# A change to a kernel

A Trainium2 kernel in raw Bass. Each change is traced through the code before it is run; then its result is given, and at the end why.

## The inputs

From the reference program:

~~~python
D_MODEL = 1024
BATCH = 1
SEQ = 512
DEPTH = 1
DEC_BATCH = 1
DEC_SEQ = 64
PAST_LEN = 512
CHUNK = 64
Q_BLOCK = 128
EPS = 1e-6
GLA_HEADS = 4
GLA_DK = 32
GLA_DV = 64
GLA_GATE_RANK = 16
GLA_TAU = 16.0
POOL_WINDOWS = (2, 4, 8, 16)
POOL_GROUP = 64
POOL_WIDTH = 256
POOL_HIST = 15
DIFF_HEADS = 4
DIFF_DH = 64
DIFF_DV = 128
MEM_LEN = 256
MEM_HEADS = 4
MEM_DH = 128
N_GROUPS = 4
EXPERTS_PER_GROUP = 4
N_EXPERTS = 16
TOP_K = 2
EXPERT_HIDDEN = 512
GLA_QK = GLA_HEADS * GLA_DK
GLA_V = GLA_HEADS * GLA_DV
DIFF_QK = DIFF_HEADS * 2 * DIFF_DH
DIFF_V = DIFF_HEADS * DIFF_DV
MIX_WIDTH = GLA_V + POOL_WIDTH + DIFF_V
IN_SIZES = (GLA_QK, GLA_QK, GLA_V, GLA_V, GLA_GATE_RANK, POOL_WIDTH, DIFF_QK, DIFF_QK, DIFF_V)
IN_WIDTH = 2 * GLA_QK + 2 * GLA_V + GLA_GATE_RANK + POOL_WIDTH + 2 * DIFF_QK + DIFF_V
kernel_name = 'hybrid_stream_encoder_step'
~~~

The reference program's inputs, by name, type and shape:

~~~text
x_prompt: float32 [1, 512, 1024]
x_sample: float32 [1, 64, 1024]
mem_prompt: float32 [1, 256, 1024]
cache_diff_k: float32 [1, 1, 512, 4, 128]
cache_diff_v: float32 [1, 1, 512, 4, 128]
cache_mem_k: float32 [1, 1, 256, 4, 128]
cache_mem_v: float32 [1, 1, 256, 4, 128]
state_gla: float32 [1, 1, 4, 32, 64]
state_pool: float32 [1, 1, 15, 256]
norm_mix_g: float32 [1, 1024]
w_in: float32 [1, 1024, 2576]
w_gla_a2: float32 [1, 16, 128]
b_gla_a: float32 [1, 128]
gla_norm_g: float32 [1, 64]
pool_w: float32 [1, 4, 64, 64]
pool_scale: float32 [1, 256]
lambda_q1: float32 [1, 64]
lambda_k1: float32 [1, 64]
lambda_q2: float32 [1, 64]
lambda_k2: float32 [1, 64]
diff_norm_g: float32 [1, 128]
w_out: float32 [1, 1024, 1024]
norm_mem_g: float32 [1, 1024]
mem_norm_g: float32 [1, 1024]
w_mem_q: float32 [1, 1024, 512]
w_mem_kv: float32 [1, 1024, 1024]
w_mem_o: float32 [1, 512, 1024]
norm_ffn_g: float32 [1, 1024]
w_router_group: float32 [1, 1024, 4]
b_router_group: float32 [1, 4]
w_router_expert: float32 [1, 1024, 16]
b_router_expert: float32 [1, 16]
w_exp_gate: float32 [1, 16, 1024, 512]
w_exp_up: float32 [1, 16, 1024, 512]
w_exp_down: float32 [1, 16, 512, 1024]
final_norm_g: float32 [1024]
~~~

## The kernel

This version passes the check below. Parts that the changes do not touch are left out, as marked.

~~~python
import math
from contextlib import ExitStack
import concourse.bass as bass
from concourse import mybir
F32 = mybir.dt.float32
F32R = mybir.dt.float32r
BF16 = mybir.dt.bfloat16
I32 = mybir.dt.int32
ALU = mybir.AluOpType
ACT = mybir.ActivationFunctionType
AX = mybir.AxisListType
P = 128
D = 1024
KB = D // P
SEQ, DEC, PAST, MEM = 512, 64, 512, 256
TOK = SEQ + DEC
TILES = 5
ROWS = [P, P, P, P, DEC]
# ... lines 19 to 27 left out
GROUPS, PER, E = 4, 4, 16
HID = 512
EXP_CLAMP = 40.0
UNIT = 4 * 512
# ... lines 32 to 35 left out
EMPTY = 2047
# ... lines 37 to 50 left out
    seen, out, bank = {"A": 0, "V": 0}, {}, 1
    for n, (key, who, *named) in enumerate(plan):
        place = named[0] if named else 1 - bank
        bank = place if place < 2 else bank
# ... lines 55 to 59 left out
def projection_plan():
    plan = [(("G", t), row_reader(t), (0, 1, 2, 3, 0)[t]) for t in range(TILES)]
# ... lines 62 to 67 left out
    for t in range(TILES):
        beside = [(("w_out", c, t - 1), "V", 1) for c in range(2)] if t else [(("memv", i), "A", 1) for i in range(2)]
        plan += beside[:1] + [(("diff_o", t), "V", 0)] + beside[1:] if t == TILES - 1 else beside + [(("diff_o", t), "V", 0)]
    plan += [(("w_out", c, TILES - 1), "V", 1 - c) for c in range(2)]
    plan += [(("mem_q", 0), "A")]
    for t in range(TILES):
        plan += [(("mem_q", t + 1), row_reader(t + 1))] if t + 1 < TILES else []
        plan += [(("w_mem_o", 0, t - 1), "V")] if t else []
        plan += [(("w_mem_o", 1, t - 1), "V")] if t == TILES - 1 else []
        plan += [(("mem_o", t), "V")]
        plan += [(("w_mem_o", 1, t - 1), "V")] if t and t < TILES - 1 else []
# ... lines 79 to 85 stand in the diff
def transpose_plan():
    plan = [(("G", t), "V", 0) for t in range(TILES)]
    plan += [(("R", g), "A", 1 - g) for g in range(2)]
    plan += [(("U", t), "A", 1) for t in range(TILES)]
    plan += [(("K", t), "A", 1) for t in range(TILES)]
    plan += [(("kend", g), "V", g) for g in range(2)]
# ... lines 92 to 110 left out
    plan = []
# ... lines 112 to 119 left out
    plan = [(("gate",), "V")] + [(("kv", g), "V") for g in range(3)]
# ... lines 121 to 128 left out
PJ, TR, SC = numbered(projection_plan()), numbered(transpose_plan()), numbered(score_plan())
# ... lines 130 to 134 left out
def layer_program(nc, A, O):
    ctx = ExitStack()
    with ctx:
        def sem(name):
            return ctx.enter_context(nc.semaphore(name))
# ... lines 140 to 144 left out
        h3_rows = nc.dram_tensor("h3_rows", (TOK, D), F32).ap()
# ... lines 146 to 148 left out
        def at(name, off, shape, dt=F32):
            return nc.alloc_sbuf_tensor_at(name, shape, dt, offset=off)
        def put(name, shape, dt=F32):
            size = math.prod(shape[1:]) * (2 if dt == BF16 else 4)
            off, place[0] = place[0], place[0] + (size + 31) // 32 * 32
            return at(name, off, shape, dt)
# ... lines 155 to 157 left out
        ident = put("ident", [P, P])
# ... lines 159 to 165 left out
        before = put("before", [P, P], BF16)
        onesb = put("onesb", [P, P], BF16)
        eidx = put("eidx", [P, E])
        tokid = put("tokid", [P, 2, TILES, 2], I32)
        chosen = put("chosen", [P, TILES, E], BF16)
# ... lines 171 to 179 stand in the diff
        small = put("small", [P, 2])
        tiny = put("tiny", [P, 48])
        extra_i = put("extra_i", [1, MAX_EXTRA + 1], I32)
        idx_extra = put("idx_extra", [P, 2], I32)
# ... lines 184 to 205 left out
        R_H = region(16384)
# ... lines 207 to 213 left out
        scratch = at("scratch", R_H, [P, 4096])
        R_MG, R_Q, R_K = region(9216), region(9216), region(9216)
# ... lines 216 to 228 left out
        R_MK, R_MV = region(4096), region(4096)
# ... lines 230 to 236 left out
        R_F = region(52480)
# ... lines 238 to 251 left out
        S = at("S", R_S, [P, 9, GH * GV])
# ... lines 253 to 286 left out
        wh = [at(f"wh{i}", off, [P, UNIT], F32R) for i, off in enumerate(
            (R_MG, R_ROW, R_RING + 6 * 4 * UNIT, R_RING + 7 * 4 * UNIT))]
        wl = [at(f"wl{i}", off, [P, UNIT], F32R) for i, off in enumerate((R_Q, R_K, R_MV, R_F))]
        xgh = at("xgh", R_F + 8192, [P, 2, KB, P], F32R)
        y = at("y", R_F + 16384, [P, 2, D])
        xg = at("xg", R_F + 24576, [P, 2, D])
        xgl = at("xgl", R_F + 32768, [P, 2, KB, P], F32R)
# ... lines 294 to 305 left out
        pj = [pb("pj0"), pb("pj1")]
        tr = [pb("tr_v"), pb("tr_a")]
        sc = ctx.enter_context(nc.psum_tensor("scores", [P, 4 * 512], F32))
# ... lines 309 to 315 left out
        hot5, m5, k5 = scratch[:, 840:940], scratch[:, 940:965], scratch[:, 965:990]
        r160 = scratch[:, 664:824]
        r20 = [scratch[:, 100 + 20 * i:120 + 20 * i].rearrange("p (t n) -> p t n", t=TILES) for i in range(6)]
        r5 = [scratch[:, 220 + 5 * i:225 + 5 * i] for i in range(7)]
        r80 = [scratch[:, 260 + 80 * i:340 + 80 * i].rearrange("p (t n) -> p t n", t=TILES) for i in range(4)]
        rank4 = scratch[:, 590:594]
# ... lines 322 to 333 stand in the diff
        px = [sc[:, 0:512], sc[:, 512:1024]]
        py = [sc[:, 1024:1536], sc[:, 1536:2048]]
# ... lines 336 to 362 left out
        pj_full, pj_act, pj_dve = sem("pj_full"), sem("pj_act"), sem("pj_dve")
# ... lines 364 to 366 left out
        dve_step, act_step, pool_step = sem("dve_step"), sem("act_step"), sem("pool_step")
# ... lines 368 to 380 left out
        hi_done, lo_done, pe_unit = sem("hi_done"), sem("lo_done"), sem("pe_unit")
        xt_done, xh_done, xl_done = sem("xt_done"), sem("xh_done"), sem("xl_done")
        sg_done, h_done, ht_done, hh_done, hl_done = (sem(n) for n in ("sg_done", "h_done", "ht_done", "hh_done", "hl_done"))
        y_done, out_ready, last_sum, last_ready = sem("y_done"), sem("out_ready"), sem("last_sum"), sem("last_ready")
        xg_in, y_out = ([sem(n + "0"), sem(n + "1")] for n in ("xg_in", "y_out"))
        acc_in = [sem(f"acc_in{t}") for t in range(TILES)]
        out_stored, last_in, last_out = sem("out_stored"), sem("last_in"), sem("last_out")
# ... lines 388 to 393 stand in the diff
        END_ORDER = list(range(TILES + 2))
        RS = {k: n for n, k in enumerate(
# ... lines 396 to 423 left out
        def pj_read(eng, key):
            read_out(eng, PJ, pj_act, pj_dve, key)
# ... lines 426 to 462 left out
        def _(sp):
            def unit(n):
                return A["dense"][n, :, 0:4 * DENSE[n][3]]
            def dense_load(n):
                if n >= DRING:
                    sp.wait_ge(pj_full, PJ[UNIT_USER[n - DRING]][0] + 1)
# ... lines 469 to 502 left out
            sp.wait_ge(pj_full, PJ[("Q", 1)][0] + 1)
# ... lines 504 to 521 left out
            def load(n_slot, free, name, e, part):
                free()
                src = A[name][part, e if isinstance(e, int) else bass.ds(e, 1)]
# ... lines 525 to 527 left out
            def step_load(e, j, last=False):
                name, who, part = step_unit(j, last)
                n = 6 * e + j + 2
                def free():
# ... lines 532 to 538 stand in the diff
                            tr_read(sp, ("x2", TILES - 1, g))
                    else:
                        sp.wait_ge(lo_done, n - (RING - 1))
                load(n % RING, free, name, e + who, part)
            def acc_store(t):
                pj_read(sp, ("w_mem_o", 1, t))
                sp.dma_start(acc_rows[P * t:P * t + ROWS[t], :], x_tile(t)).then_inc(acc_out, 16)
            for n in range(2):
                load(n, lambda: sp.wait_ge(pj_full, PJ[("mem_q", 4)][0] + 1), "w_exp_gate", 0, n)
            for e in range(E):
                for j in range(4 if e == E - 1 else 6):
# ... lines 550 to 552 left out
                    if e == 0 and j == 4:
                        for t in range(3, TILES):
                            acc_store(t)
                        sp.dma_start(gfin[:, :], A["final_norm_g"].unsqueeze(0).to_broadcast([P, D])).then_inc(gfin_in, 16)
# ... lines 557 to 563 left out
            sp.wait_ge(lo_done, NMOE - 6)
# ... lines 565 to 572 left out
            with sp.If(rounds > 0):
                sp.wait_ge(out_stored, 16 * TILES)
                with sp.Fori(0, rounds) as i:
                    e = sp.value_load(extra_i[0:1, bass.ds(i, 1)], min_val=0, max_val=E - 1)
                    for k in range(6):
                        name, part = ("w_exp_gate", "w_exp_up", "w_exp_down")[k // 2], k % 2
                        load(k, lambda: sp.wait_ge(lo_done, NMOE + 6 * i + (k - 5)), name, e, part)
# ... lines 580 to 588 left out
        def _(pool):
            steps = [0]
            def link(ins):
                steps[0] += 1
                ins.then_inc(pool_step, 1)
                pool.wait_ge(pool_step, steps[0])
# ... lines 595 to 608 left out
            ready(pool.affine_select(out=before[:, :], in_=before[:, :], compare_op=ALU.is_ge, fill=0.0, base=-1,
                                     pattern=[[1, P]], channel_multiplier=-1))
            ready(pool.memset(onesb[:, :], 1.0))
            ready(pool.memset(neghalf[:, :], -0.5))
            link(pool.memset(own[:, :], 0.0))
            for h in range(GH - 1):
                link(pool.memset(own[GK * h:GK * (h + 1), GV * h:GV * (h + 1)], 1.0))
# ... lines 616 to 624 stand in the diff
                link(pool.memset(hide_q[DH * m:DH * m + 1, 0:CH], 1.0))
            ready(pool.memset(hide_k[:, :], -1e30))
            link(pool.memset(keep, 1.0))
# ... lines 628 to 667 left out
            for g, win in enumerate((win_a, win_b, win_a, win_b)):
# ... lines 669 to 671 left out
                pool.tensor_tensor(ext[rows, b, 16:W], win[rows, b, 16:W], ext[rows, b, 16:W], ALU.subtract)\
# ... lines 673 to 677 left out
            for key in list(RS)[6 + TILES:RS[("end", END_COLS[0])]]:
                root(key)
# ... lines 680 to 688 stand in the diff
            def scatter(b, idx):
                pool.indirect_dma_start(acc_rows, bass.IndirectOffsetOnAxis(ap=idx, axis=0), y[:, b, :], None,
# ... lines 691 to 697 stand in the diff
            pool.wait_ge(acc_out, 16 * TILES)
            for e in range(E - 2):
                pool.wait_ge(xt_done, 2 * e + 2)
                gather(e % 2, idx_sb[:, e + 2:e + 3])
# ... lines 702 to 704 left out
                scatter(e % 2, idx_sb[:, e:e + 1])
            def sums(dst, e, landed):
                pool.indirect_dma_start(dst, None, acc_rows, bass.IndirectOffsetOnAxis(ap=idx_sb[:, e:e + 1], axis=0),
                                        bounds_check=TOK - 1, oob_is_err=False).then_inc(landed, 16)
            def out_scatter(rows, rows_idx, dec_idx):
                pool.indirect_dma_start(O[0][0], bass.IndirectOffsetOnAxis(ap=rows_idx, axis=0), rows, None,
                                        bounds_check=SEQ - 1, oob_is_err=False).then_inc(last_out, 16)
                pool.indirect_dma_start(O[1][0], bass.IndirectOffsetOnAxis(ap=dec_idx, axis=0), rows, None,
                                        bounds_check=DEC - 1, oob_is_err=False).then_inc(last_out, 16)
# ... lines 714 to 729 left out
            with pool.If(rounds > 0):
                pool.wait_ge(table_empty, 16)
                pool.wait_ge(slots_ready, 1)
                for i in range(2):
                    for t in range(TILES):
                        r = ROWS[t]
                        pool.indirect_dma_start(slots, bass.IndirectOffsetOnAxis(ap=slot_i[0:r, i, t:t + 1], axis=0),
                                                tokid[0:r, i, t, :], None, bounds_check=SLOT_ROWS - 1,
                                                oob_is_err=False).then_inc(table_out, 16)
# ... lines 739 to 744 left out
                with pool.Fori(0, rounds) as i:
                    pool.wait_ge(xt_done, 2 * E + 2 * i)
# ... lines 747 to 764 left out
        def _(act):
            steps = [0]
            def link(ins):
                steps[0] += 1
                ins.then_inc(act_step, 1)
                act.wait_ge(act_step, steps[0])
            def split_hi(e, b, j):
                n = 6 * e + j + 2
                s4 = n % WR
                act.wait_ge(moe_in[n % RING], 16 * (n // RING + 1))
                if not fixed(6 * e + j + 2 if isinstance(e, int) else e, WR):
                    act.wait_ge(pe_unit, 6 * e + (j - 1))
                act.activation(wh[s4][:, :], moe_raw[n % RING][:, :], ACT.Copy).then_inc(hi_done, 1)
# ... lines 778 to 794 left out
            def w_high(n):
                name, r, _, w = DENSE[n]
                slot = w_hi[:, n % DRING, 0:4 * w]
                if n in (MQ_UNIT, MQ_UNIT + 1):
                    act.wait_ge(mq_in[n - MQ_UNIT], 16 + 16 * (n - MQ_UNIT))
                    act.wait_ge(pj_full, PJ[UNIT_USER[n - DRING]][0] + 1)
# ... lines 801 to 818 left out
            def pj_out(key, dst, scale=None, at=None):
                act.wait_ge(pj_full, PJ[key][0] + 1)
# ... lines 821 to 946 left out
            for t in range(TILES):
                if t in (2, 3):
                    w_high(8 + t)
                if t < 4:
                    pj_out(("V", t), vrow[:, t, :], rs[:, 1, t:t + 1]).then_inc(pj_act, 1)
# ... lines 952 to 959 left out
            def pool_high(n):
                key, b = POOL_USES[n], POOL_USES[n][1]
                act.wait_ge(pj_full, PJ[key][0] + 1)
# ... lines 963 to 977 left out
            for t in range(TILES):
                j, r = PJ[("gla_o", t)][3], ROWS[t]
                act.wait_ge(pj_full, PJ[("gla_o", t)][0] + 1)
                if t:
                    act.wait_ge(ms_dve, t)
                act.activation(gla_sq[0:r, :], pj[j][0:r, 0:256], ACT.Square, scale=0.125).then_inc(sq_act, 1)
# ... lines 984 to 1008 left out
            def mixd_high(t):
                if t:
                    act.wait_ge(pj_full, PJ[("w_out", 1, t - 1)][0] + 1)
# ... lines 1012 to 1028 left out
            for s, (t, h) in enumerate(STEPS):
# ... lines 1030 to 1039 left out
                if h == HEADS - 1:
                    act.wait_ge(pj_full, PJ[("diff_o", t)][0] + 1)
# ... lines 1042 to 1050 left out
            act.wait_ge(pj_full, PJ[("diff_o", 4)][0] + 1)
# ... lines 1052 to 1088 left out
            def h3_out_of(t):
                act.wait_ge(h3_ready, t + 1)
                act.dma_start(h3_rows[P * t:P * t + ROWS[t], :], h3[0:ROWS[t], t % 2, :]).then_inc(h3_out[t % 2], 16)
# ... lines 1092 to 1097 left out
            act.dma_start(gffn[:, :], A["norm_ffn_g"].to_broadcast([P, D])).then_inc(gffn_in, 16)
            exps_m(0)
            for t in range(TILES):
                if t + 1 < TILES:
# ... lines 1102 to 1114 stand in the diff
                if t:
                    x2_square(t - 1)
            def logits_out(t):
# ... lines 1118 to 1122 left out
            logits_out(2)
            x2_out(TILES - 1)
            h3_out_of(TILES - 2)
# ... lines 1126 to 1132 stand in the diff
                act.activation(v, v, ACT.Exp).then_inc(route_exp, 1)
            act.activation(small[0:1, 1:2], neghalf[0:1, 0:1], ACT.Silu)
            def x_hi(e, b):
                for g in range(2):
                    act.wait_ge(xt_done, 2 * e + (g + 1))
                    if not fixed(e, 2):
                        act.wait_ge(pe_unit, 6 * e - 8)
                    act.activation(xgh[:, b, 4 * g:4 * g + 4, :], px[g].rearrange("p (k q) -> p k q", k=4),
                                   ACT.Copy).then_inc(xh_done, 1)
            def silu(e, bank, units):
                act.wait_ge(pe_unit, units)
# ... lines 1144 to 1146 left out
            def hid_hi(e, b, units=None):
                act.wait_ge(ht_done, e + 1)
                if not fixed(e, 2):
                    act.wait_ge(pe_unit, 6 * e - 4)
                act.activation(hTh[:, b, :, :], ph[:, :].rearrange("p (k q) -> p k q", k=4), ACT.Copy)\
                    .then_inc(hh_done, 1)
            def y_evac(g, b, c, units, stores):
                act.wait_ge(pe_unit, units)
# ... lines 1155 to 1160 left out
            def step(e, b, last=False):
                first = fixed(e, 1)
# ... lines 1163 to 1173 left out
                if not first:
                    y_evac(gsl[:, e - 1:e], 1 - b, 1, 6 * e + 2, None)
                for j in range(3, 9):
# ... lines 1177 to 1186 stand in the diff
                end_square(t)
            act.wait_ge(next_sum, 1)
# ... lines 1189 to 1193 left out
            with act.If(rounds > 0):
                y_evac(1.0, 1, 0, NMOE - 1, 8 * E - 16)
                y_evac(1.0, 1, 1, NMOE, None)
                with act.Fori(0, rounds) as i:
                    r, units = i + E, 6 * i + NMOE
                    act.wait_ge(pe_unit, units)
                    x_hi(r, 0)
                    for k in range(6):
# ... lines 1202 to 1204 left out
                        if k >= WR:
                            act.wait_ge(pe_unit, units + (k - 3))
                        act.activation(wh[k % WR][:, :], moe_raw[k][:, :], ACT.Copy).then_inc(hi_done, 1)
# ... lines 1208 to 1217 left out
        def _(dve):
            steps = [0]
            def link(ins):
                steps[0] += 1
                ins.then_inc(dve_step, 1)
                dve.wait_ge(dve_step, steps[0])
            def tt(out, a, b, op):
                return dve.tensor_tensor(out, a, b, op)
            def tr_wait(key):
                dve.wait_ge(tr_full, TR[key][0] + 1)
            def split_lo(e, b, j):
                n = 6 * e + j + 2
                s4 = n % WR
                dve.wait_ge(hi_done, n + 1)
                tt(wl[s4][:, :], moe_raw[n % RING][:, :], wh[s4][:, :].bitcast(F32), ALU.subtract).then_inc(lo_done, 1)
            def low_T(key, dst, hi, n, r=P):
# ... lines 1234 to 1236 left out
                tt(dst, src, hi.bitcast(F32), ALU.subtract).then_inc(tr_dve, 1)
            def w_low(n, ks=range(4)):
# ... lines 1239 to 1243 left out
                if name in GAIN_OF:
                    for k in ks:
                        dve.wait_ge(w_hi_done, 4 * n + k + 1)
                        dve.scalar_tensor_tensor(out=w_lo[:, n % DRING, w * k:w * k + w], in0=srcs[k],
                                                 scalar=gains[:, GAIN_OF[name], r // P + k:r // P + k + 1],
                                                 in1=w_hi[:, n % DRING, w * k:w * k + w].bitcast(F32),
                                                 op0=ALU.mult, op1=ALU.subtract).then_inc(w_lo_done, 1)
                else:
                    dve.wait_ge(w_hi_done, 4 * n + 4)
                    tt(w_lo[:, n % DRING, 0:4 * w], raw[:, n % DRING, 0:4 * w], w_hi[:, n % DRING, 0:4 * w].bitcast(F32),
                       ALU.subtract).then_inc(w_lo_done, 4)
# ... lines 1255 to 1260 left out
            def x_half_low(t, g, n):
                ks = slice(4 * g, 4 * g + 4)
                dve.wait_ge(xT_hi_done, n)
                tt(xT_lo[:, t, ks, :], xT_raw[:, t, ks, :], xT_hi[:, t, ks, :].bitcast(F32), ALU.subtract).then_inc(xT_lo_done, 1)
            def x_low(t):
                dve.wait_ge(xT_hi_done, t + 4)
                if t < 4:
                    dst, src, hi = xT_lo[:, t], xT_raw[:, t], xT_hi[:, t]
                else:
                    dst, src, hi = xT_pack[:, :, DEC:P], xsT_raw, xT_pack[:, :, 0:DEC]
                tt(dst[:, :, :], src[:, :, :], hi[:, :, :].bitcast(F32), ALU.subtract).then_inc(xT_lo_done, 1)
            def fold(key, scale, *parts):
                j = PJ[key][3]
                dve.wait_ge(pj_full, PJ[key][0] + 1)
                for i, (dst, cs) in enumerate(parts):
# ... lines 1276 to 1280 left out
                    else:
                        ins.then_inc(pj_dve, 1)
# ... lines 1283 to 1410 left out
            def head_norm(key, width, dst, gain_bc, ready, free_key):
# ... lines 1412 to 1419 left out
                dve.wait_ge(pj_dve, PJ[free_key][2] + 1)
# ... lines 1421 to 1434 left out
            def pool_low(h):
                key, b = POOL_USES[h], POOL_USES[h][1]
                dst, hi = ((plT_lo[:, b, :], plT_hi[:, b, :]), (plT_pack[:, b, DEC:P], plT_pack[:, b, 0:DEC]))[h % 2]
                dve.wait_ge(high_done, HIGH[key] + 1)
                dve.scalar_tensor_tensor(out=dst, in0=pj_of(key)[:, 0:(SEQ, DEC)[h % 2]], scalar=pscale[:, b:b + 1],
                                         in1=hi.bitcast(F32), op0=ALU.mult, op1=ALU.subtract).then_inc(pj_dve, 1)
# ... lines 1441 to 1496 left out
            def add_rows(name, c, t, dst, src):
                j, r, h = PJ[(name, c, t)][3], ROWS[t], slice(512 * c, 512 * c + 512)
                dve.wait_ge(pj_full, PJ[(name, c, t)][0] + 1)
                if t < 4:
                    tt(dst[:, t, h], pj[j][:, :], src[:, t, h], ALU.add).then_inc(pj_dve, 1)
                else:
                    link(tt(dst[0:r, t, h], pj[j][0:r, :], src[0:r, t, h], ALU.add))
                    tt(dst[0:r, t, h], pj[j][r:P, :], dst[0:r, t, h], ALU.add).then_inc(pj_dve, 1)
# ... lines 1505 to 1547 left out
            def mem_o_low(t):
# ... lines 1549 to 1552 left out
                tt(dst, src, omT_hi[:, t % 2, :, 0:r].bitcast(F32), ALU.subtract).then_inc(pj_dve, 1)
            def logits(t):
                r, j = ROWS[t], PJ[("router", t)][3]
                dve.wait_ge(pj_full, PJ[("router", t)][0] + 1)
                dve.wait_ge(rs_ready, RS[("x2", t)] + 1)
                dve.scalar_tensor_tensor(out=lg[0:r, t, :], in0=pj[j][0:r, 0:20], scalar=rs[0:r, 3, t:t + 1],
                                         in1=br[0:r, :], op0=ALU.mult, op1=ALU.add).then_inc(pj_dve, 1)
# ... lines 1560 to 1584 left out
            for t in range(TILES):
                r = ROWS[t]
                sc_read(dve, ("mem", t))
# ... lines 1588 to 1593 stand in the diff
                if t + 1 == TILES - 1:
                    dve.wait_ge(tr_full, TR[("mq", 2)][0] + 1)
                    dve.wait_ge(rs_ready, RS[("x1", 4)] + 1)
                    fold(("mem_q", 4), rs[0:DEC, 2, 4:5], (rowbuf[0:DEC, 0, :], slice(0, 512)))
                if t:
                    add_rows("w_mem_o", 0, t - 1, X, xw)
# ... lines 1600 to 1606 stand in the diff
                    x1_T(t + 2)
                if t + 1 < TILES:
                    max_m(t + 1)
# ... lines 1610 to 1631 left out
            dve.wait_ge(pj_dve, PJ[("router", 4)][2] + 1)
            def bc(ap, n):
                return ap.unsqueeze(len(ap.shape)).to_broadcast(list(ap.shape) + [n])
            first = eidx[:, 0:4]
# ... lines 1636 to 1654 left out
            tt(hot1, all5[:, :, 1:5, :], bc(group, 4), ALU.mult)
            first_best(by_group(r80[0]), r20[3], r20[4], hot2, rank_g)
            link(tt(hot2, hot2, bc(group, 4), ALU.mult))
            tt(chosen[:, :, :], r80[1], r80[2], ALU.add).then_inc(chosen_ready, 1)
            for i in range(2):
# ... lines 1660 to 1672 stand in the diff
            dve.wait_ge(pj_full, PJ[("entries",)][0] + 1)
            parts = pj[PJ[("entries",)][3]][:, 0:2 * E].rearrange("p (c e) -> p c e", c=2)
            link(dve.tensor_scalar(listed, parts[:, 0], -64.0, float(EMPTY), ALU.mult, ALU.add))
            tt(idx_sb[:, :], listed, parts[:, 1], ALU.subtract).then_inc(pj_dve, 1)
            link(tt(r20[3], r20[3], group, ALU.mult))
            dve.tensor_reduce(r5[3], r20[3], AX.X, ALU.add).then_inc(route_arg, 1)
            link(dve.tensor_copy(posc, pj[PJ[("pos",)][3]][:, 0:96]))
            pos, cnt = posc[:, 0:80].rearrange("p (t e) -> p t e", e=E), posc[:, 80:96]
# ... lines 1681 to 1688 left out
            link(dve.tensor_copy(gpart[:, 0], gate[:, :, :]))
            link(tt(grest, gate[:, :, :], gpart[:, 0], ALU.subtract))
# ... lines 1691 to 1697 stand in the diff
                       bc(gpart[:, :, i, :].rearrange("p c t -> p t c"), E), ALU.mult)
                    ins = tt(gheld[:, i, :, 3, :], r80[i + 1], chosen[:, :, E - 1:E].to_broadcast([P, TILES, E]), ALU.mult)
                ins.then_inc(gheld_ready, 1)
                dve.tensor_copy(tokid[:, :, :, 1].bitcast(F32), gate[:, :, :])
            def gates_out():
                dve.wait_ge(pj_full, PJ[("gates",)][0] + 1)
                parts = py[0][:, 0:4 * E].rearrange("p (c e) -> p c e", c=4)
                link(dve.tensor_copy(gsl[:, :], parts[:, 0]))
                link(tt(gsl[:, :], gsl[:, :], parts[:, 1], ALU.add))
                link(dve.tensor_copy(idx_f[:, 0:1], parts[:, 3, E - 2:E - 1]))
                tt(gsl[:, :], gsl[:, :], parts[:, 2], ALU.add).then_inc(pj_dve, 1)
# ... lines 1709 to 1716 left out
            def extra_lists(part):
                if part == 0:
                    dve.wait_ge(pj_dve, PJ[("gates",)][2] + 1)
# ... lines 1720 to 1725 left out
                if part == 2:
# ... lines 1727 to 1729 left out
                    dve.tensor_copy(last_tok[:, :], idx_sb[:, E - 1:E].to_broadcast([P, P])).then_inc(last_tok_ready, 1)
# ... lines 1731 to 1752 left out
            def x_lo(e, b):
                for g in range(2):
                    dve.wait_ge(xh_done, 2 * e + (g + 1))
                    tt(xgl[:, b, 4 * g:4 * g + 4, :], px[g].rearrange("p (k q) -> p k q", k=4),
                       xgh[:, b, 4 * g:4 * g + 4, :].bitcast(F32), ALU.subtract).then_inc(xl_done, 1)
            def hidden(e, units):
                dve.wait_ge(sg_done, e + 1)
                dve.wait_ge(pe_unit, units)
# ... lines 1761 to 1767 left out
            def hid_lo(e, b):
                dve.wait_ge(hh_done, e + 1)
                tt(hTl[:, b, :, :], ph[:, :].rearrange("p (k q) -> p k q", k=4),
                   hTh[:, b, :, :].bitcast(F32), ALU.subtract).then_inc(hl_done, 1)
            def step(e, b, last=False):
# ... lines 1773 to 1781 left out
                for j in range(3, 9):
# ... lines 1783 to 1786 left out
                    if e == E - 2 and j == 6:
                        dve.wait_ge(last_tok_T, 1)
                        dve.tensor_scalar(shared[:, :], px[0][:, 0:P], next_tok, None, ALU.is_equal).then_inc(shared_ready, 1)
# ... lines 1790 to 1805 left out
            def last_add(c):
                h = slice(512 * c, 512 * c + 512)
                dve.wait_ge(pe_unit, NMOE - 1 + c)
# ... lines 1809 to 1819 stand in the diff
            for t in range(1, TILES):
                out_tile("end", t)
# ... lines 1822 to 1827 left out
            with dve.If(rounds > 0):
                with dve.Fori(0, rounds) as i:
                    r, units = i + E, 6 * i + NMOE
                    x_lo(r, 0)
                    for k in range(6):
# ... lines 1833 to 1835 left out
                        tt(wl[k % WR][:, :], moe_raw[k][:, :], wh[k % WR][:, :].bitcast(F32), ALU.subtract)\
                            .then_inc(lo_done, 1)
# ... lines 1838 to 1841 left out
        def _(pe):
# ... lines 1843 to 1847 left out
            def mm(out, lhsT, rhs, start, stop):
                return pe.matmul(out, lhsT, rhs, start=start, stop=stop, skip_group_check=True)
# ... lines 1850 to 1856 left out
            def project(key, t, hi, lo, units, w, part=None):
# ... lines 1858 to 1869 left out
                if part != 0:
                    ins.then_inc(pj_full, 1)
# ... lines 1872 to 1900 left out
            def gate_logits():
# ... lines 1902 to 1905 left out
                mm(half(("gate",))[:, 512:TOK], wa2[:, :], gaT[:, 512:TOK], True, True).then_inc(sc_full, 1)
# ... lines 1907 to 1946 left out
            def gla_out(t):
# ... lines 1948 to 1956 left out
                ins.then_inc(pj_full, 1)
# ... lines 1958 to 1966 left out
            def pool_map(n):
# ... lines 1968 to 1971 left out
                mm(pj_of(POOL_USES[n])[:, 0:w], poolw[:, b, :], ext[:, b, c0:c0 + w], True, True).then_inc(pj_full, 1)
# ... lines 1973 to 2042 left out
            for s, (t, h) in enumerate(STEPS):
# ... lines 2044 to 2067 left out
                if h == HEADS - 1:
                    ins.then_inc(pj_full, 1)
# ... lines 2070 to 2085 left out
            def mem_q(t):
                for g in range(2):
                    tr_read(pe, ("x1", t, g))
                hi, lo = (lambda k: x1T_hi[:, t % 2, k, :]), (lambda k: x1T_lo[:, t % 2, k, :])
# ... lines 2090 to 2102 left out
            def w_mem_o(c, t):
                hi, lo = (lambda k: omT_hi[:, t % 2, k, :]), (lambda k: omT_lo[:, t % 2, k, :])
                pj_read(pe, ("mem_o", t))
                project(("w_mem_o", c, t), t, hi, lo if t < 4 else None, (MO_UNIT + c,), 512)
            def router(t):
# ... lines 2108 to 2112 left out
                ins.then_inc(pj_full, 1)
# ... lines 2114 to 2120 left out
            for t in range(TILES):
# ... lines 2122 to 2143 left out
                ins.then_inc(pj_full, 1)
# ... lines 2145 to 2164 left out
            def logits_T(t):
                j = claim("pj", PJ, PJ_KEYS, ("router", t), pj_act, pj_dve)
                sc_read(pe, ("lt", t))
                pe.transpose(pj[j][0:ROWS[t], 0:20], lgT[:, t - 2, 0:ROWS[t]], ident[0:20, 0:20]).then_inc(pj_full, 1)
            def keep_warm(n):
                pe.wait_ge(hi_done, 1)
                for _ in range(n):
                    mm(py[1], wh[0][:, 0:P], wh[0][:, 0:512], True, True)
# ... lines 2173 to 2180 left out
            keep_warm(17)
            pe.wait_ge(chosen_ready, 1)
            j = claim("pj", PJ, PJ_KEYS, ("pos",), pj_act, pj_dve)
            mm(pj[j][:, 0:96], onesb[:, :], hide_q[:, CH:CH + 32].unsqueeze(1).to_broadcast([P, 3, 32]), True, False)
            for i in range(TILES):
                r = ROWS[i]
                mm(pj[j][:, E * i:E * i + E], before[0:r, :], chosen[0:r, i, :], False, False)
# ... lines 2188 to 2203 stand in the diff
                    for t in range(TILES):
                        r = ROWS[t]
                        ins = mm(py[0][:, 0:4 * E], placed[0:r, i, t, :], gheld[0:r, i, t].rearrange("p v e -> p (v e)"),
                                 i == 0 and t == 0, i == 1 and t == TILES - 1)
                ins.then_inc(pj_full, 1)
            def x_turn(e, buf, landed):
                pe.wait_ge(xg_in[buf], landed)
                for g in range(2):
                    if not fixed(e, 1):
                        pe.wait_ge(xl_done, 2 * e + (g - 1))
                    for k in range(4):
                        ins = pe.transpose(px[g][:, P * k:P * k + P], xg[:, buf, P * (4 * g + k):P * (4 * g + k) + P],
                                           ident[:, :])
                    ins.then_inc(xt_done, 1)
# ... lines 2218 to 2221 left out
            def split_mm(out, hi, lo, slot, start, stop):
# ... lines 2223 to 2227 left out
                ins.then_inc(pe_unit, 1)
            def gate_or_up(bank, buf, part, slot, split):
                pe.wait_ge(lo_done, split)
                split_mm(bank[:, :], xgh[:, buf, 4 * part:4 * part + 4, :], xgl[:, buf, 4 * part:4 * part + 4, :], slot,
                         part == 0, part == 1)
# ... lines 2233 to 2239 left out
            def down(e, c, buf, slot, split):
# ... lines 2241 to 2244 left out
                pe.wait_ge(lo_done, split)
                split_mm(py[c], hTh[:, buf, :, :], hTl[:, buf, :, :], slot, not is_step(e, E - 1), True)
            def step(e, b, last=False):
                s4 = lambda j: (2 + 6 * b + j) % WR
                first = fixed(e, 1)
                if not last:
                    x_turn(e + 1, 1 - b, 8 * e + (16 if b == 0 else 24))
                if not first:
# ... lines 2253 to 2258 stand in the diff
                        pe.wait_ge(last_tok_ready, 1)
                        pe.transpose(px[0][:, 0:P], last_tok[:, :], ident[:, :]).then_inc(last_tok_T, 1)
                    if not first:
                        pe.wait_ge(sg_done, e)
                    for part in range(2):
                        gate_or_up(pg[1 - b], 1 - b, part, s4(2 + part), 6 * e + (5 + part))
# ... lines 2265 to 2270 left out
                if first:
                    pj_read(pe, ("gates",))
# ... lines 2273 to 2284 stand in the diff
                for b in range(2):
                    step(2 * i + b, b)
# ... lines 2287 to 2345 left out
    arrays, ins, laid = {}, {}, laid_out(_np, inputs)
# ... lines 2347 to 2349 left out
        ins[name] = nc.dram_tensor(f"in_{name}", a.shape, mybir.dt.from_np(a.dtype), kind="ExternalInput").ap()
# ... lines 2351 to 2354 left out
~~~

## The check

Each version is built for the chip and then run in the instruction-level simulator with its race detector on. The run must end, and the outputs must be finite and agree with the reference within bounds. A version can fail by a data race, a semaphore race, a deadlock, NaN or inf, wrong values, a read of memory that it has not written, or a refusal by the build. The simulator fills memory that was never written with NaN and refuses most reads of bytes that still belong to an earlier tile.

## Change 1, to the kernel above

~~~diff
--- before.py
+++ after.py
@@ -79,7 +79,7 @@
         plan += [(("router", t - 3), "V")] if t >= 3 else []
     plan += [(("w_mem_o", c, TILES - 1), "V") for c in range(2)]
     plan += [(("router", t), "V") for t in range(2, TILES)]
-    plan += [(("pos",), "V"), (("entries",), "V"), (("gates",), "V")]
+    plan += [(("pos",), "V", 1), (("first",), "V", 3), (("entries",), "V", 0), (("gates",), "V")]
     return plan
 def key_blocks(t):
     return t + 1 if t < 4 else 5
@@ -171,9 +171,12 @@
         empty = put("empty", [P, 2 * SLOT_ROWS // P], I32)
         gate = put("gate", [P, 2, TILES])
         slot_i = put("slot_i", [P, 2, TILES], I32)
-        lane = put("lane", [P, P])
+        lane = put("lane", [P, P + 1])
         entry = put("entry", [P, TILES, 2])
         idx_sb = put("idx_sb", [P, E], I32)
+        idx_first = put("idx_first", [P, 2], I32)
+        first_base = put("first_base", [P, 2])
+        twice = put("twice", [P, TILES, 2], BF16)
         idx_dec = put("idx_dec", [P, 1], I32)
         idx_next = put("idx_next", [P, 2], I32)
         gsl = put("gsl", [P, E])
@@ -322,12 +325,14 @@
         more, upto, base, ones16 = (scratch[:, 600 + 16 * i:616 + 16 * i] for i in range(4))
         r8x16 = scratch[0:1, 680:680 + MAX_EXTRA * E].rearrange("p (i e) -> p i e", e=E)
         placed = at("placed", R_H + 4096, [P, 2, TILES, P], BF16)
+        placed_first = at("placed_first", R_H + 7936, [P, TILES, P], BF16)
         held = at("held", R_H + 9728, [P, 2, TILES, 2, E], BF16)
         gheld = at("gheld", R_H + 6656, [P, 2, TILES, 4, E], BF16)
         gpart = at("gpart", R_H + 11328, [P, 3, 2, TILES], BF16)
         grest = scratch[:, 2810:2820].rearrange("p (i t) -> p i t", i=2)
         idx_f = scratch[:, 2996:3001]
         listed = scratch[:, 2760:2760 + E]
+        key_first, listed_first = scratch[:, 2780:2780 + TILES], scratch[:, 2790:2792]
         posc, posi = scratch[:, 2640:2736], [scratch[:, 2740 + 5 * i:2745 + 5 * i] for i in range(2)]
         extra_f = scratch[0:1, 820:820 + MAX_EXTRA]
         pg, pu, ph = pj, tr[0], tr[1]
@@ -388,6 +393,7 @@
         next_in, next_sum, next_ready = sem("next_in"), sem("next_sum"), sem("next_ready")
         last_tok_ready, last_tok_T, shared_ready = sem("last_tok_ready"), sem("last_tok_T"), sem("shared_ready")
         acc_again, out_again = sem("acc_again"), sem("out_again")
+        half_in = sem("half_in")
         y_all, xg_clear, place_ready, gheld_ready = sem("y_all"), sem("xg_clear"), sem("place_ready"), sem("gheld_ready")
         END_COLS = [(0, 1), (1, 3), (3, TILES), (TILES, TILES + 1), (TILES + 1, TILES + 2)]
         AGAIN_COLS = [(0, 3), (3, TILES)]
@@ -532,7 +538,7 @@
                     if n < 6:
                         sp.wait_ge(pj_full, PJ[("mem_q", 4) if n < 4 else ("w_mem_o", 1, 4)][0] + 1)
                     elif n < RING:
-                        sp.wait_ge(xg_in[0], 16)
+                        sp.wait_ge(half_in, 16)
                         sp.wait_ge(acc_out, 16 * TILES)
                         sp.wait_ge(h3_ready, TILES)
                         for g in range(2):
@@ -616,9 +622,12 @@
             ready(pool.memset(own[GK * 3:P, GV * 3:], 1.0))
             ready(pool.iota(eidx[:, :], [[1, E]], base=0, channel_multiplier=0, allow_small_or_imprecise_dtypes=True))
             ready(pool.iota(tokid[:, :, :, 0], [[0, 2], [P, TILES]], base=0, channel_multiplier=1))
-            link(pool.iota(lane[:, :], [[1, P]], base=0, channel_multiplier=0, allow_small_or_imprecise_dtypes=True))
+            link(pool.iota(lane[:, :], [[1, P + 1]], base=0, channel_multiplier=0, allow_small_or_imprecise_dtypes=True))
             link(pool.iota(entry[:, :, 0], [[-2, TILES]], base=30, channel_multiplier=0, allow_small_or_imprecise_dtypes=True))
             link(pool.iota(entry[:, :, 1], [[0, TILES]], base=127, channel_multiplier=-1, allow_small_or_imprecise_dtypes=True))
+            link(pool.tensor_scalar(twice[:, :, :], entry[:, :, :], 2.0, None, ALU.mult))
+            for c in range(2):
+                link(pool.memset(first_base[:, c:c + 1], 2.0 * EMPTY + c))
             ready(pool.memset(empty[:, :], EMPTY))
             link(pool.memset(hide_q[:, :], 0.0))
             for m in range(2):
@@ -680,9 +689,15 @@
             pj_read(pool, ("w_mem_o", 1, TILES - 1))
             pool.memset(xg[:, :, :], 0.0).then_inc(xg_clear, 1)
             pool.wait_ge(xg_clear, 1)
-            pj_read(pool, ("entries",))
             pool.wait_ge(h3_out[0], 16 * 3)
             pool.wait_ge(h3_out[1], 16 * 2)
+            pj_read(pool, ("first",))
+            halves = h3_rows.rearrange("t (c d) -> (t c) d", c=2)
+            for c in range(2):
+                pool.indirect_dma_start(xg[:, 0, 512 * c:512 * c + 512], None, halves,
+                                        bass.IndirectOffsetOnAxis(ap=idx_first[:, c:c + 1], axis=0), bounds_check=2 * TOK - 1,
+                                        oob_is_err=False).then_inc((xg_in[0], half_in)[c], 16)
+            pj_read(pool, ("entries",))
             def gather(b, idx):
                 pool.indirect_dma_start(xg[:, b, :], None, h3_rows, bass.IndirectOffsetOnAxis(ap=idx, axis=0),
                                         bounds_check=TOK - 1, oob_is_err=False).then_inc(xg_in[b], 16)
@@ -691,7 +706,6 @@
                                         bounds_check=TOK - 1, oob_is_err=False, compute_op=ALU.add).then_inc(y_out[b], 16)
             def mark(n):
                 return pool.tensor_tensor(pool_mark[:, n:n + 1], neghalf[0:1, 0:1], neghalf[0:1, 1:2], ALU.add)
-            gather(0, idx_sb[:, 0:1])
             gather(1, idx_sb[:, 1:2])
             pool.memset(xs[:, :], 0.0).then_inc(xg_clear, 1)
             pool.wait_ge(xg_clear, 2)
@@ -1102,13 +1116,15 @@
                     mq_out(t + 1)
                 tr_out(("pm", t, 0), pmT[:, t % 2, 0:4, 0:ROWS[t]], heads_view(tr[1], 4, ROWS[t]))
                 if t == TILES - 1:
-                    split_hi(0, 0, -2)
+                    split_hi(0, 0, -1)
                 act.wait_ge(pj_full, PJ[("mem_o", t)][0] + 1)
                 high(("mem_o", t), omT_hi[:, t % 2, :, 0:ROWS[t]], heads_view(pj[PJ[("mem_o", t)][3]], 4, ROWS[t]))
                 if t + 2 < TILES:
                     x1_high(t + 2)
                 if t + 1 < TILES:
                     exps_m(t + 1)
+                if t == TILES - 2:
+                    split_hi(0, 0, -2)
                 if t >= 2:
                     h3_out_of(t - 2)
                     x2_out(t - 2)
@@ -1126,7 +1142,7 @@
             logits_out(3)
             logits_out(4)
             h3_out_of(TILES - 1)
-            for j in (-1, 0, 1):
+            for j in range(2):
                 split_hi(0, 0, j)
             for i, v in enumerate((r20[1], r5[3])):
                 act.wait_ge(route_arg, i + 1)
@@ -1177,10 +1193,11 @@
                     if j == 6:
                         hid_hi(e, b)
                     split_hi(e, b, j)
+                if first:
+                    pj_read(act, ("gates",))
                 y_evac(gsl[:, e:e + 1], b, 0, 6 * e + 7, 8 * e - 8 * b)
             x_hi(0, 0)
             split_hi(0, 0, 2)
-            pj_read(act, ("gates",))
             for e in range(E):
                 step(e, e % 2, last=e == E - 1)
             for t in range(3, TILES):
@@ -1588,6 +1605,8 @@
                 link(dve.reciprocal(nrec[0:r, t % 2, :], psumm[0:r, t % 2, :]))
                 tt(probm[0:r, t % 2, :, :], probm[0:r, t % 2, :, :],
                    nrec[0:r, t % 2, :].unsqueeze(2).to_broadcast([r, MH, MEM]), ALU.mult).then_inc(pm_ready, 1)
+                if t == TILES - 1:
+                    split_lo(0, 0, -2)
                 tr_wait(("pm", t, 1))
                 dve.tensor_copy(pmT[:, t % 2, 4:8, 0:r], tr[0][:, :].rearrange("p (h q) -> p h q", h=4)[:, :, 0:r])\
                     .then_inc(tr_dve, 1)
@@ -1600,7 +1619,7 @@
                 if t + 1 < TILES:
                     q_T(t + 1)
                 else:
-                    split_lo(0, 0, -2)
+                    split_lo(0, 0, -1)
                     add_rows("w_mem_o", 1, t - 1, X, xw)
                 mem_o_low(t)
                 if t + 2 < TILES:
@@ -1660,13 +1679,22 @@
                 ins = tt(held[:, i], r80[i + 1].unsqueeze(2).to_broadcast([P, TILES, 2, E]), bc(entry[:, :, :], E), ALU.mult)
             link(ins)
             dve.wait_ge(pj_full, PJ[("pos",)][0] + 1)
+            pos_first = pj[PJ[("pos",)][3]][:, 0:80].rearrange("p (t e) -> p t e", e=E)[:, :, 0]
+            link(dve.scalar_tensor_tensor(out=key_first, in0=pos_first, scalar=1.0, in1=chosen[:, :, 0], op0=ALU.add,
+                                          op1=ALU.mult))
+            tt(placed_first[:, :, :], lane[:, 1:P + 1].unsqueeze(1).to_broadcast([P, TILES, P]), bc(key_first, P), ALU.is_equal)\
+                .then_inc(place_ready, 1)
             both = scratch[:, 340:500].rearrange("p (i n) -> p i n", i=2)
             at_pos = pj[PJ[("pos",)][3]][:, 0:80].unsqueeze(1).to_broadcast([P, 2, 80])
             tt(r160.rearrange("p (i n) -> p i n", i=2), both, at_pos, ALU.mult).then_inc(pj_dve, 1)
+            dve.wait_ge(pj_full, PJ[("first",)][0] + 1)
+            link(dve.scalar_tensor_tensor(out=listed_first, in0=px[1][:, 0:1].to_broadcast([P, 2]), scalar=-64.0,
+                                          in1=first_base[:, :], op0=ALU.mult, op1=ALU.add))
+            tt(idx_first[:, :], listed_first, px[1][:, 1:2].to_broadcast([P, 2]), ALU.subtract).then_inc(pj_dve, 1)
             dve.wait_ge(pj_dve, PJ[("pos",)][2] + 1)
             link(dve.tensor_reduce(scratch[:, 2740:2750], r160.rearrange("p (n e) -> p n e", e=E), AX.X, ALU.add))
             for i in range(2):
-                tt(placed[:, i], lane[:, :].unsqueeze(1).to_broadcast([P, TILES, P]), bc(posi[i], P), ALU.is_equal)\
+                tt(placed[:, i], lane[:, 0:P].unsqueeze(1).to_broadcast([P, TILES, P]), bc(posi[i], P), ALU.is_equal)\
                     .then_inc(place_ready, 1)
             tt(r20[1], lg[:, :, 0:4], bc(group_max, 4), ALU.subtract).then_inc(route_arg, 1)
             link(tt(r20[3], r20[3], best, ALU.subtract))
@@ -1691,7 +1719,6 @@
             link(dve.tensor_copy(gpart[:, 1], grest))
             link(tt(grest, grest, gpart[:, 1], ALU.subtract))
             link(dve.tensor_copy(gpart[:, 2], grest))
-            split_lo(0, 0, -1)
             def gates_held():
                 for i in range(2):
                     tt(gheld[:, i, :, 0:3, :], r80[i + 1].unsqueeze(2).to_broadcast([P, TILES, 3, E]),
@@ -1809,11 +1836,11 @@
                 dve.wait_ge(last_in, 16)
                 tt(xs[:, h], xs[:, h], py[c], ALU.add).then_inc(last_sum, 1)
             x_lo(0, 0)
-            gates_held()
             for j in range(3):
                 split_lo(0, 0, j)
-                if j == 1:
-                    gates_out()
+                if j == 0:
+                    gates_held()
+            gates_out()
             dve.wait_ge(gfin_in, 16)
             for e in range(E):
                 step(e, e % 2, last=e == E - 1)
@@ -2188,16 +2215,22 @@
                 ins = mm(pj[j][:, E * i + E:96], onesb[0:r, :],
                          chosen[0:r, i, :].unsqueeze(1).to_broadcast([r, TILES - i, E]), False, i == TILES - 1)
             ins.then_inc(pj_full, 1)
-            keep_warm(6)
+            keep_warm(3)
+            pe.wait_ge(place_ready, 1)
+            for t in range(TILES):
+                r = ROWS[t]
+                ins = mm(px[1][:, 0:2], placed_first[0:r, t, :], twice[0:r, t, :], t == 0, t == TILES - 1)
+            ins.then_inc(pj_full, 1)
+            keep_warm(9)
             j = claim("pj", PJ, PJ_KEYS, ("entries",), pj_act, pj_dve)
             for i in range(2):
-                pe.wait_ge(place_ready, i + 1)
+                pe.wait_ge(place_ready, i + 2)
                 for t in range(TILES):
                     r = ROWS[t]
                     ins = mm(pj[j][:, 0:2 * E], placed[0:r, i, t, :], held[0:r, i, t].rearrange("p v e -> p (v e)"),
                              i == 0 and t == 0, i == 1 and t == TILES - 1)
             ins.then_inc(pj_full, 1)
-            keep_warm(22)
+            keep_warm(8)
             def gates():
                 pe.wait_ge(gheld_ready, 1)
                 for i in range(2):
@@ -2253,6 +2286,8 @@
                     pe.wait_ge(h_done, e)
                 for part in range(2):
                     gate_or_up(pu, b, part, s4(part), 6 * e + (3 + part))
+                    if first and part == 0:
+                        gates()
                 if not last:
                     pe.wait_ge(xl_done, 2 * e + 4)
                     if is_step(e, E - 2):
@@ -2273,12 +2308,26 @@
                 for c in range(2):
                     j = (2 if last else 4) + c
                     down(e, c, b, s4(j), 6 * e + (3 + j))
-            x_turn(0, 0, 16)
+            def half_turn(g):
+                pe.wait_ge((xg_in[0], half_in)[g], 16)
+                for k in range(4):
+                    ins = pe.transpose(px[g][:, P * k:P * k + P], xg[:, 0, P * (4 * g + k):P * (4 * g + k) + P], ident[:, :])
+                ins.then_inc(xt_done, 1)
+            half_turn(0)
             pj_read(pe, ("entries",))
             for part in range(2):
+                pe.wait_ge(xh_done, part + 1)
+                pe.wait_ge(lo_done, part + 1)
+                for k in range(4):
+                    w, hi = slice(512 * k, 512 * k + 512), xgh[:, 0, 4 * part + k, :]
+                    mm(pg[0][:, :], hi, wh[part][:, w], part == 0 and k == 0, False)
+                    mm(pg[0][:, :], hi, wl[part][:, w], False, False)
+                if part == 0:
+                    half_turn(1)
                 pe.wait_ge(xl_done, part + 1)
-                gate_or_up(pg[0], 0, part, part, part + 1)
-            gates()
+                for k in range(4):
+                    ins = mm(pg[0][:, :], xgl[:, 0, 4 * part + k, :], wh[part][:, 512 * k:512 * k + 512], False, part == 1 and k == 3)
+                ins.then_inc(pe_unit, 1)
             for e in range(2):
                 step(e, e)
             with pe.Fori(1, E // 2 - 1) as i:
~~~

### Trace

1. The hunks, in order.
- `projection_plan`: `pos` fixed on place 1, new key `first` on place 3, `entries` on 0, `gates` after.
- SBUF: `lane` grows to P+1; new `idx_first`, `first_base`, `twice` (BF16).
- Scratch: `placed_first` at R_H+7936, `key_first` 2780:2785, `listed_first` 2790:2792.
- Semaphore `half_in`; the SP load for 6 <= n < RING waits on it instead of `xg_in[0]`.
- Pool: constants added; `gather(0, idx_sb[:, 0:1])` becomes two half gathers.
- ACT: the split for j = -1 moves into the memory loop, that for j = -2 one trip earlier in it; `pj_read(act, ("gates",))` moves into step 0.
- DVE: low splits move earlier; `first` arithmetic added; `gates_held`/`gates_out` move later.
- PE: the `first` matmuls into `px[1]`, new `keep_warm` counts, `gates()` inside step 0, `half_turn`, first gate unit written out.

2. Plan numbers. PE increments `pj_full` for pos, first, entries, gates in that order. DVE increments `pj_dve` at the r160 product, at `idx_first`, at `idx_sb`, and in `gates_out`: the same order. `bank = place if place < 2 else bank` keeps place 3 from moving the alternation. Is pos on 1 safe, as DVE copies `posc` after entries? Entries and `pg[0]` are bank 0. Bank 1 is next written by the gate of expert 1, behind `lo_done` 5, which DVE gives after the copy. The counts and banks hold.

3. Scratch bytes past R_H. `placed` has 2*5*128*2 = 2560 bytes: 4096 to 6656. `gheld` has 1280: 6656 to 7936. `placed_first` has 1280: 7936 to 9216. `held` starts at 9728. `listed` covers floats 2760:2776, `key_first` 2780:2785, `listed_first` 2790:2792, `grest` 2810. There is no printed overlap. SBUF growth is 32 bytes each for four tiles, 128 bytes; the total cannot be formed.

4. Values of the new index. `before` with base -1 is one for k < m, so pos is an exclusive rank, and the initial matmul adds the zeros of `hide_q[:, CH:CH+32]`. `key_first` = (pos+1)*chosen, which is 0 where the token is not chosen. `lane[:, 1:P+1]` holds 1..128, so rank 0 matches slot 0 and a key of 0 matches nothing. `twice` holds 60-4t and 254-2p; 254 is twice a 7-bit integer and exact in BF16. Token 128t+p gives 4094+c-64*(60-4t)-(254-2p) = 256t+2p+c, row c of the half view. An empty slot gives 4094 or 4095, past 2*TOK-1 = 1151, so it is skipped and the zeros of the `xg` memset remain. Does row 64 and up of tile 4 enter? The matmul slices `[0:r, t]`, so no.

5. Operands. Both new DVE operations on `px[1]` have one PSUM input and one SBUF input, within the PSUM page of the Trainium skill's limit of one PSUM tensor input. `key_first` reads PSUM pos and SBUF `chosen`. Is `chosen` complete? PE waits `chosen_ready` before the matmuls whose `pj_full` DVE awaits. `listed_first` and `key_first` pass through `link` before use. Pool only touches SBUF for `twice` and `first_base`; both are linked before the later `ready(pool.memset(empty...))`, and no `ready` count changes. `entry` stands beside them and reaches DVE the same way; PE sees `twice` through DVE's `place_ready`.

6. `place_ready`: DVE gives 1 at `placed_first`, then 2 and 3 at `placed`. PE waits 1, then i+2 = 2 and 3. `lane[:, 0:P]` is now cut in the printed user. Other users of `lane` or `place_ready` in omitted lines are not decidable.

7. Bank of `px[1]` (sc columns 512:1024). PE writes two columns after `place_ready` 1, which follows all logits; DVE reads them behind `pj_full`. `keep_warm` writes `py[1]`, another bank. Next writer is `half_turn(1)`, which waits `half_in` 16. That DMA is issued after `pj_read(pool, ("first",))`, hence after DVE's last read. Ordered.

8. Gather semaphores. Half 0 gives `xg_in[0]` 16, half 1 gives `half_in` 16; each is its own semaphore, so neither DMA can fill the other's count. `x_turn(2, 0, 8+24)` expects `xg_in[0]` 32 = 16 + the gather of expert 2. That gather waits `xt_done` 2, so PE has waited for both halves. Expert 1: `xg_in[1]` 16, as before. Does `half_in` still tell SP that `h3` is free? Pool waits `h3_out[0]` 48 and `h3_out[1]` 32 before either half is issued, so yes.

9. Written-out first unit. Trip part 0: `xh_done` 1, `lo_done` 1, four pairs hi*wh and hi*wl with start only at k = 0, then `half_turn(1)`, then `xl_done` 1 and lo*wh. Part 1 uses `xh_done` 2, `lo_done` 2, `xl_done` 2, stop at k = 3. Does the transpose between clear bits of the sum? It writes `px[1]`, while the sum lives in `pj[0]`, and the zero region is one bank. `pe_unit` ends at 2, as step 0 expects. `pj_read(pe, ("entries",))` precedes the first write of `pg[0]`.

10. Waits around step 0. ACT `x_hi` needs `xt_done` 2; PE gives it before waiting `xl_done`. DVE `x_lo` then gives 1 and 2. ACT `split_hi(0,0,2)` is n = 4, slot 0, and waits `pe_unit` 1, given after the last read of slot 0. PE up part 0 needs `lo_done` 3 (DVE j = 0), then `gheld_ready` (`gates_held`, next on DVE), then `lo_done` 4 (j = 1). DVE j = 2 needs `hi_done` 5. `gates_out` then finds `pj_full`. ACT reaches gates only before its first use of `gsl`, and PE `down` sits behind `pj_read(pe, ("gates",))`, protecting `py[0]`. No cycle.

11. Moved splits. `hi_done` order stays n = 0, 1, 2, 3, 4. At ACT t = 3 the split of n = 0 waits `moe_in[0]`, loaded after `mem_q` 4; `exps_m(4)` just before already depends on that product. DVE at t = 4 waits `hi_done` 1, then 2; the second needs ACT's `tr_out(("pm", 4, 0))`, whose `pm_ready` DVE has already given. Both loads come from SP's first loop over n in range(2). No deadlock.

12. Do the earlier writes hit live data? `wh[0]` is at R_MG, `wh[1]` at R_ROW, `wl[0]` at R_Q, `wl[1]` at R_K. If `rowbuf` is what R_ROW holds, its last use is the transposes of memory query 4, and `pm` of tile 4 follows those on PE. The earliest new write relative to its neighbours is `wl[0]`, now before `tr_wait(("pm", 4, 1))`, so it would be wrong if `probm` lay in R_Q. The lines placing `probm`, `pmT` and `x1T` are left out; no printed line shows an overlap.

13. Does moving `gates()` behind `pe_unit` 2 expose `placed` or `gheld` to ACT's `silu` output? The placement of that output is left out. `hTh` is written only after `h_done`, which needs both up units, the second of which follows `gates()` on PE. Nothing printed shows a fault.

14. Weighing. Index arithmetic, semaphore totals, banks and wait order all close. The riskiest new access is the split into R_Q, R_K, R_MG and R_ROW during the memory loop, closed only in part by the waits on `hi_done` and on the `pm` transposes; a data race there is the remaining alternative. For `px[1]`, the closing line is `pj_read(pool, ("first",))`. The forecast is that the version passes.

Verdict before the run: it passes the check (chance of passing: 75 in 100).

### Result

The version passed the check. It also gave the right result on a Trainium2 chip.

## Why change 1 passed

A near version failed with a data race:

~~~text
PsumBankConflict: PSUM bank conflict (core 0): PE WRITE(pj0) and the earlier DVE READ(pj0) both use PSUM bank 0, partitions 0-31, and nothing orders them: the earlier instruction is DVE instruction #467 and engine PE is only synchronized with DVE instructions through #466.
Prior Instruction I-3502 : DVE TensorCopy out=[dt.float32@scratch_101_set+2640:[[4096, 128], [1, 96]]] in=[dt.float32@pj0_set:[[512, 128], [1, 96]]]  update:S[dve_step]++1
[cut]
~~~

From that version to this one:

~~~diff
--- before.py
+++ after.py
@@ -80,5 +80,5 @@
     plan += [(("w_mem_o", c, TILES - 1), "V") for c in range(2)]
     plan += [(("router", t), "V") for t in range(2, TILES)]
-    plan += [(("pos",), "V"), (("first",), "V", 3), (("entries",), "V"), (("gates",), "V")]
+    plan += [(("pos",), "V", 1), (("first",), "V", 3), (("entries",), "V", 0), (("gates",), "V")]
     return plan
 def key_blocks(t):
~~~

The weak point is the late read `link(dve.tensor_copy(posc, pj[PJ[("pos",)][3]][:, 0:96]))`. DVE issues it after the `idx_sb` operation that raises `pj_dve` for `entries`, so `pj_read(pe, ("entries",))` does not cover it. The hand-written first gate unit writes `pg[0]`, which is `pj[0]`, after `xh_done` 1 and `lo_done` 1, before any wait on `xl_done`.

In the near version all but `first` alternated, and the message shows `posc` read from `pj0` while PE writes `pj0`. PE was ordered only through DVE #466. The copy is #467. #466 is likely the `r5[3]` reduce, reached through `route_arg`, ACT and `xh_done`.

`(("pos",), "V", 1)` and `(("entries",), "V", 0)` move that read to bank 1. The last reader of bank 0 is then `idx_sb`, covered by `pj_read`. Bank 1 is next written by `pg[1]` in step 0, after `lo_done` 5, which DVE gives at `split_lo(0, 0, 2)`, after the linked copy.

The earlier kernel kept the copy in order because its first `gate_or_up` followed `pe.wait_ge(xl_done, part + 1)`, and DVE issues `x_lo` after the copy. The rule, one bank and two engines need an order, is in the message and the PSUM page of the Trainium skill.

The trace in hindsight. The forecast was right. Step 2 decided it: it asked about the late `posc` copy, and named bank 1 and `lo_done` 5. Step 9 supplied the other half, `pj_read` before `pg[0]`.

Step 12 is false in "The earliest new write relative to its neighbours is `wl[0]`": `wh[0]` comes first, since `split_hi(0, 0, -2)` now runs at `t == TILES - 2` and `split_lo` waits for its `hi_done`.

Step 13 misstates the move in "moving `gates()` behind `pe_unit` 2". The earlier kernel already called `gates()` after both gate units, so after `pe_unit` 2. The change puts it behind the first up unit, `pe_unit` 3.

Steps 12 and 13 rested on left-out placements. The pass settles for the simulator that no race shows in R_MG, R_Q, R_K or R_ROW, or around `placed` and `gheld`; the chip run gave the right result. Step 14 ranked the split into R_Q, R_K, R_MG and R_ROW as riskiest and passed over the `pj0` read that the near version broke.

To carry over. When a consumer's first PSUM write is moved ahead of a wait, list every read of that bank, including copies issued after the reader's release increment, and find the remaining wait that covers each. An inserted plan entry without a named place can also flip the bank of the entries after it; here `first`, on place 3, did not.
